# A change to a kernel

A Trainium2 kernel in raw Bass. Each change is traced through the code before it is run; then its result is given, and at the end why.

## The inputs

From the reference program:

~~~python
D_MODEL = 1024
BATCH = 1
SEQ = 512
DEPTH = 2
PLE_DIM = 256
N_EVEN = (DEPTH + 1) // 2
N_ODD = DEPTH // 2
DA_HEADS = 4
DA_HEAD_DIM = 64
DA_V_DIM = 2 * DA_HEAD_DIM
DA_QK_WIDTH = DA_HEADS * 2 * DA_HEAD_DIM
DA_WIDTH = DA_HEADS * DA_V_DIM
HG_HEADS = 4
HG_KDIM = 128
HG_VDIM = 128
HG_KWIDTH = HG_HEADS * HG_KDIM
HG_WIDTH = HG_HEADS * HG_VDIM
HG_CHUNK = 64
DL_HEADS = 16
DL_HEAD_DIM = D_MODEL // DL_HEADS
DL_PAIRS = ((128, 1), (512, 4), (2048, 16))
FFN_DIM = 4 * D_MODEL
ROPE_THETA = 500000.0
ROT_DIM = 64 // 4
ALPHA = (2 * DEPTH) ** 0.25
BETA = (8 * DEPTH) ** -0.25
LN_EPS = 1e-5
Q_BLOCK = 128
DEPTH_2 = 1
GRID_W = 64
N_MEM = 256
EPS = 1e-6
ATT_HEADS = 8
ATT_KV_HEADS = 2
ATT_HEAD_DIM = 64
ATT_WIDTH = ATT_HEADS * ATT_HEAD_DIM
KV_WIDTH = ATT_KV_HEADS * ATT_HEAD_DIM
ROPE_THETA_2 = 10000.0
SGU_GROUPS = 4
SGU_WIDTH = 512
SGU_GROUP_CH = SGU_WIDTH // SGU_GROUPS
SGU_CHUNK = 128
IN_COLS = ATT_WIDTH + 2 * KV_WIDTH + 2 * SGU_WIDTH + 2 * D_MODEL
TOP_K = 2
def setup_inputs(seed=0):
    out = dict(first_inputs(seed))
    for name, value in second_inputs(seed + 1).items():
        if name != "x":
            out[name + "_2"] = value
    return out
def setup_inputs(seed=0):
    import zlib
    import numpy as np
    out = dict(_drawn_inputs(seed))
    spreads = {}
    factors = {'da_lambda': 7.727,
     'da_subln_g': 7.756,
     'hg_lb_logits': 8.0,
     'hg_norm_g': 7.515,
     'ple_norm_g': 3.038,
     'g_q_2': 8.0,
     'g_k_2': 5.934,
     'sgu_ln_b_2': 5.336,
     'g_cross_2': 3.749,
     'g_mem_2': 2.675,
     'b_rg_2': 35.388,
     'b_re_2': 39.403}
    for name, (base, spread) in spreads.items():
        noise = np.random.default_rng([zlib.crc32(name.encode()), seed]).standard_normal(out[name].shape)
        drawn = base * np.exp(spread * noise) if base else spread * noise
        out[name] = __import__('jax').numpy.asarray(drawn.astype(out[name].dtype))
    for name, factor in factors.items():
        out[name] = (out[name] * factor).astype(out[name].dtype)
    return out
~~~

## The kernel

This version passes the check below. Parts that the changes do not touch are left out, as marked.

~~~python
import itertools
import numpy as np
import concourse.bass as bass
from concourse import mybir
from contextlib import ExitStack
F32 = mybir.dt.float32
F32R = mybir.dt.float32r
U32 = mybir.dt.uint32
ACT = mybir.ActivationFunctionType
ALU = mybir.AluOpType
AX = mybir.AxisListType
P = 128
S = 512
NT = S // P
# ... lines 15 to 23 left out
HALF = 512
# ... lines 25 to 30 left out
C_IDENT = 0
C_CAUSAL = C_IDENT + P
# ... lines 33 to 84 left out
        self.after = None
# ... lines 86 to 92 left out
        self.before = []
# ... lines 94 to 122 left out
class Steps:
    def __init__(self, eng, sem):
        self.eng, self.sem, self.n, self.i, self.stride = eng, sem, 0, None, 0
    def mark(self, ins):
        self.n += 1
        ins.then_inc(self.sem, 1)
        return self.n
    def wait(self, n=None):
        self.eng.wait_ge(self.sem, at(self.n if n is None else n, self.stride, self.i))
    def do(self, ins):
        self.mark(ins)
        self.wait()
# ... lines 135 to 139 left out
def bass_two_blocks(nc, t, consts, route_consts, tokens, slot_y, out):
    ctx = ExitStack()
    with ctx:
# ... lines 143 to 145 left out
        def sem(name):
            if name not in sems:
                sems[name] = ctx.enter_context(nc.semaphore(name.replace(".", "_")))
            return sems[name]
# ... lines 150 to 156 left out
        spare = sb("spare", [P, 2 * 8 * S])
# ... lines 158 to 161 left out
        stat = sb("stat", [P, 160])
# ... lines 163 to 190 left out
        banks = ctx.enter_context(nc.psum_tensor("bank", [P, 8, HALF], F32))
        bank = [banks[:, b, :] for b in range(8)]
# ... lines 193 to 199 left out
        ident = cst[:, C_IDENT:C_IDENT + P]
# ... lines 201 to 214 left out
        nlam = small[:, 680:681]
        lam_t = small[:, 682:684]
        eps1, eps2 = small[:, 684:685], small[:, 685:686]
        row_sum = small[:, 712:720].rearrange("p (s c) -> p s c", c=2)
        sums = small[:, 748:764].rearrange("p (s c) -> p s c", c=2)
        inverse = small[:, 732:748].rearrange("p (h s c) -> p h s c", h=2, c=2)
        neg_max = small[:, 720:728].rearrange("p (s c) -> p s c", c=2)
        inv_sum = small[:, 728:732].rearrange("p (s c) -> p s c", c=2)
# ... lines 223 to 225 left out
        sd = stat[:, 64:96]
        rs = stat[:, 96:128]
        ms = stat[:, 128:160]
# ... lines 229 to 267 left out
        tail0 = tail_groups(0, t["ev_w_out"][0], 0)
        tail0[0][0].srcs = [tail0[0][0].srcs[j] for j in (2, 3, 0, 1)]
        tail0[0][0].chunks = [4, 6, 0, 2]
# ... lines 271 to 349 left out
        d_probs, d_pt, d_o = area(14336, 3, 2, S), area(10240, 2, 2, S), area(12288, NT, HALF)
# ... lines 351 to 375 left out
        for name, k in (("x", 8), ("mix0b", 4), ("mix0a", 4), ("p0", 2), ("ln1_0", 8), ("ln2_0", 8), ("x1", 8),
                        ("p1", 2), ("ln1_1", 8), ("ln2_1", 8), ("m2", 8), ("sgu", 4), ("merged", 8),
# ... lines 378 to 386 left out
        un = Count()
        for name, k in (("diff", 16), ("dilated", 32), ("gqa", 16), ("cross", 8)):
            un.add(name, k)
# ... lines 390 to 392 left out
        def toks_of(tile):
            return slice(tile * P, (tile + 1) * P)
# ... lines 395 to 399 left out
        class Step:
            def __init__(self, scores, keys, mask, values, out):
                self.scores, self.keys, self.mask, self.values, self.out = scores, keys, mask, values, out
                self.dv = values[0][0].shape[-1]
        def pair(qt, kt, hp, i, keys, k_at):
            return [(qt[rows_of(c), hp, toks_of(i)], kt[rows_of(c), k_at, 0:keys]) for c in range(2)]
        diff_steps = [Step(pair(d_qt, d_kt, h, i, (i + 1) * P, h), (i + 1) * P, strip(C_CAUSAL, i),
# ... lines 407 to 415 left out
        cross_steps = [Step([(c_qt[:, h, toks_of(i + c)], c_kt[:, h, :]) for c in range(2)], N_MEM, None,
# ... lines 417 to 419 left out
        tr_chunks = {"p0": 2, "p1": 2, "sgu": 4, "mem": 4, "mix0b": 4, "mix0a": 4}
# ... lines 421 to 423 left out
        qt_bank = {name: 4 * (g.g % 2) for name, g in (("q0", m0_q), ("k0", m0_k), *(
            (f"qk{k}", g) for k, g in enumerate(m1_qk)), ("q2", m2_q), ("kv2", m2_kv))}
        follows = {"x": m0_hf}
        ahead = {"mix0a": tail0[0][1], "p0": tail0[0][1], "p1": tail1[0][1], "mem": m2_out[1]}
# ... lines 428 to 433 left out
        seam = {"ln1_0": Seam(tail0[0][1].g, tail0[1][0], False), "ln2_0": Seam(tail0[3][0].g - 1, tail0[3][0]),
                "x1": Seam(tail0[3][1].g, m1_qk[0]),
# ... lines 436 to 442 left out
                return bank[ahead[name].set0 + c]
            return bank[(4 * (follows[name].g % 2) + c) % 8] if name in follows else bank[c]
        for name, g in follows.items():
            g.after = name
        for name, v in seam.items():
            if v.after:
                v.after.after = name
        ot_chunks = {"dilated": 8, "gqa": 4, "cross": 4}
        pair_start = {"dilated": 0, "gqa": 8}
# ... lines 452 to 457 stand in the diff
        slots_y = slot_y.rearrange("(t p) d -> t p d", p=P)
        def of_tile(step, base, t_, i):
            return at(step * t_ + base, 2 * step, i)
        def moved(name, t_, i):
            return sem(f"{name}{t_ % 2}"), at(16 * (t_ // 2 + 1), 16, i)
        @block.sync
        def _(sp):
            def load(g, i=None):
                for j, piece in enumerate(g.srcs):
# ... lines 467 to 471 left out
            sp.dma_start(ident, consts[:, C_IDENT:C_IDENT + P]).then_inc(sem("ident_in"), 16)
# ... lines 473 to 486 left out
            tail(tail0)
# ... lines 488 to 499 left out
            def load_pieces(g, expert, i=None):
                for j, piece in enumerate(g.srcs):
# ... lines 502 to 532 left out
        def _(pool):
# ... lines 534 to 548 left out
            def tail(layer, mixer):
                pool.wait_ge(sem("at_out"), un.start[mixer])
# ... lines 551 to 594 left out
        def _(act):
# ... lines 596 to 598 left out
            def split(n, i, dn):
# ... lines 600 to 604 left out
                nc.scalar.copy(w_h[:, n % SLOTS, :], raw_of(n)).then_inc(sem("w_hi"), 1)
# ... lines 606 to 622 left out
            def attention(name, steps, probs, pt, ot_dst=None, extra=None):
                s0, n = un.start[name], len(steps)
                per = n // ot_chunks.get(name, 1)
                def exps(k):
                    w = steps[k]
                    if k >= 4:
                        act.wait_ge(sem("at_out"), s0 + k - 3)
                    if w.mask is None and k >= 3:
                        act.wait_ge(sem("at_trans"), s0 + k - 2)
                    for c in range(2):
                        p = probs[:, k % 3, c, 0:w.keys]
                        act.wait_ge(sem("at_max"), 2 * (s0 + k) + c + 1)
                        nc.scalar.activation(p, p if w.mask is not None else bank[2 * (k % 2) + c][:, 0:w.keys], ACT.Exp,
                                             scale=1.0 if w.mask is None else -1.0, bias=neg_max[:, k % 4, c:c + 1],
                                             accum_out=row_sum[:, k % 4, c:c + 1]).then_inc(sem("at_prob"), 1)
                def copy_pt(k):
                    w = steps[k]
                    act.wait_ge(sem("at_trans"), s0 + k + 1)
                    if k >= 2:
                        act.wait_ge(sem("at_values"), s0 + k - 1)
                    nc.scalar.copy(pt[:, k % 2, :, 0:w.keys], banks[:, T_BANK:T_BANK + 2, 0:w.keys])\
                        .then_inc(sem("at_ptcopy"), 1)
                def out_chunk(hp):
                    act.wait_ge(sem("ot_done"), hp + 1)
                    nc.scalar.copy(ot_dst[0][:, hp, :], bank[O_BANK][:, :]).then_inc(sem("ot_hi"), 1)
                for k in range(n + OT_LAG + 1):
                    if TRANS <= k < n + TRANS:
                        copy_pt(k - TRANS)
                    if k < n:
                        exps(k)
                    if ot_dst is not None and k >= OT_LAG and (k - OT_LAG) % per == per - 1:
                        out_chunk((k - OT_LAG) // per)
                    if extra:
                        extra(k)
            def pairs(name, steps, probs, pt, work):
                s0, n, h0, o0 = un.start[name], len(steps), pair_start[name], ot.start[name]
                def exps(k):
# ... lines 660 to 662 left out
                    if w.mask is None and k >= 3:
                        act.wait_ge(sem("at_trans"), s0 + k - 2)
                    for c in range(2):
                        p = probs[:, k % 3, c, 0:w.keys]
                        act.wait_ge(sem("at_max"), 2 * (s0 + k) + c + 1)
                        nc.scalar.activation(p, p if w.mask is not None else bank[2 * (k % 2) + c][:, 0:w.keys], ACT.Exp,
                                             scale=1.0 if w.mask is None else -1.0, bias=neg_max[:, k % 4, c:c + 1],
                                             accum_out=sums[:, k % 8, c:c + 1]).then_inc(sem("at_prob"), 1)
                for k in range(n + OT_LAG):
                    if TRANS <= k < n + TRANS:
                        t_, w = k - TRANS, steps[k - TRANS]
                        act.wait_ge(sem("at_trans"), s0 + t_ + 1)
                        if t_ >= 2:
                            act.wait_ge(sem("at_values"), s0 + t_ - 1)
                        nc.scalar.copy(pt[:, t_ % 2, :, 0:w.keys], banks[:, T_BANK:T_BANK + 2, 0:w.keys])\
                            .then_inc(sem("at_ptcopy"), 1)
                    if k < n:
                        exps(k)
                    if k >= 7 and k % 4 == 3:
                        hp = (k - 7) // 4
                        act.wait_ge(sem("at_out"), s0 + 4 * hp + 4)
                        nc.scalar.copy(xt_or(name)[0][:, hp, :], work[:, 2, :]).then_inc(sem("ot_hi"), 1)
# ... lines 685 to 689 left out
            def root(name, dst, src_ap, scale, bias):
                act.wait_ge(sem(name + ".stat"), 1)
                nc.scalar.activation(dst, src_ap, ACT.Sqrt, bias=bias, scale=scale).then_inc(sem(name + ".root"), 1)
            def tile_root(name, i, col=0):
                act.wait_ge(sem(name + ".stat"), i + 1)
                nc.scalar.activation(sd[:, col + i:col + i + 1], mv[:, i, 1:2], ACT.Sqrt, bias=eps1)\
                    .then_inc(sem(name + ".root"), 1)
            def square_tile(name, src_ap, i, ready, junk=JUNK):
                act.wait_ge(*ready)
                own.do(nc.scalar.activation(junk, src_ap, ACT.Square, accum_out=ms[:, i:i + 1]))
                nc.scalar.activation(sd[:, i:i + 1], ms[:, i:i + 1], ACT.Sqrt, scale=1.0 / D, bias=eps2)\
                    .then_inc(sem(name + ".root"), 1)
            def square_sums(name, src_v, tiles, waits, junk=JUNK, c=0):
                for i in range(c, c + tiles):
# ... lines 704 to 706 left out
                    nc.scalar.activation(sd[:, i:i + 1], ms[:, i:i + 1], ACT.Sqrt, scale=1.0 / D,
                                         bias=eps1 if name.startswith("e") else eps2).then_inc(sem(name + ".root"), 1)
            def tail(layer, groups):
# ... lines 710 to 745 left out
                for i in range(NT):
                    act.wait_ge(sem("src_ready"), src.start[ln1] + i + 1)
                    nc.scalar.activation(Y[:, i, :], X[:, i, :], ACT.Copy, scale=ALPHA).then_inc(sem(f"y_{layer}"), 1)
                square_sums(f"e{layer}", E_, NT, lambda i: [(sem("freed_by_act"), plan.freed[proj[1].g][1] - 3 + i)], c=8)
                hid0 = layer * NQ * HID
                def ffn_up(g, i):
                    split_for(g, i)
                    for m in range(4):
# ... lines 754 to 760 left out
                        nc.scalar.copy(ht_h[:, h, :], slot).then_inc(sem("hid_hi"), 1)
# ... lines 762 to 823 left out
            own.do(nc.scalar.activation(lam_t, small[:, 740:742], ACT.Exp))
# ... lines 825 to 836 left out
            def decayed(h):
                act.wait_ge(sem("hg.d"), h + 1)
                nc.scalar.activation(QD, DMID, ACT.Exp).then_inc(sem("hg.e"), 1)
                nc.scalar.activation(KD, DMID, ACT.Exp, scale=-1.0).then_inc(sem("hg.e"), 1)
                nc.scalar.activation(EB, SGF[:, h, :], ACT.Exp).then_inc(sem("hg.e"), 1)
                nc.scalar.activation(KE, DEND, ACT.Exp).then_inc(sem("hg.e"), 1)
            def take(g, dst):
                for i in range(NT):
                    act.wait_ge(sem("bank_full"), g.b + i + 1)
                    nc.scalar.copy(dst[:, i, :], bank[g.set0 + i][:, :]).then_inc(sem("freed_by_act"), 1)
# ... lines 847 to 853 left out
                split(g.n + LOOK, None, 0)
                decayed(h)
                split_rest(g)
                take(g, dst)
            queries("q0", d_qt, 4, 0.125)
            queries("k0", d_kt, 4)
            root("hg", sd[:, 0:16], ms[:, 0:16], 1.0 / P, eps1)
            def hgrn_chunk(k):
                if k in (9, 11, 13, 15):
# ... lines 863 to 870 stand in the diff
                split_rest(g) if k == 0 else split_for(g)
                if 1 <= k <= 4:
                    dst = l_qt if k <= 2 else l_kt
                    queries(f"qk{k - 1}", dst[:, 4 * ((k - 1) % 2):4 * ((k - 1) % 2) + 4, :], 4,
                            0.125 if k <= 2 else 1.0)
            pairs("dilated", dilated_steps, l_probs, l_pt, l_work)
            tail(1, tail1)
            split_rest(m2_q)
            root("q", sd[:, 0:32], ms[:, 0:32], 1.0 / 64, eps2)
            split_for(m2_kv)
            split(m2_su.n + LOOK, None, 0)
            root("k", sd[:, 0:8], ms[:, 0:8], 1.0 / 64, eps2)
# ... lines 883 to 889 left out
            root("sgu", sd[:, 0:NT], mv[:, :, 1], 1.0, eps2)
# ... lines 891 to 893 left out
            nc.scalar.copy(ws_t.rearrange("p g q -> p (g q)"), bank[7][:, :]).then_inc(sem("ws_t"), 1)
            transposed("sgu", HT)
            pairs("gqa", gqa_steps, g_probs, g_pt, g_work)
            for k, g in enumerate(m2_gates):
# ... lines 898 to 914 left out
            for c in range(4):
                act.wait_ge(sem("tr_done"), tr.start["mem"] + c + 1)
                nc.scalar.copy(ht_h[:, 2 * c:2 * c + 2, 0:N_MEM], tr_bank("mem", c).rearrange("p (c k) -> p c k", c=2))\
# ... lines 918 to 939 left out
            def take(g, dst, scale, n):
                for m in range(4):
                    act.wait_ge(sem("bank_full"), g.b + m + 1)
                    nc.scalar.activation(dst[:, m, :], bank[g.set0 + m][:, 0:n], ACT.Copy, scale=scale)\
# ... lines 944 to 948 left out
            attention("cross", cross_steps, c_probs, c_pt, XT)
# ... lines 950 to 958 left out
            nc.scalar.copy(rt_h[:, :, :], rt_raw[:, :, :]).then_inc(sem("rt_hi"), 1)
            act.wait_ge(sem("rt_mm"), 1)
            nc.scalar.copy(gated[0:20, :], bank[7][0:20, :]).then_inc(sem("rt_rows"), 1)
            act.wait_ge(sem("rt.g"), 1)
            nc.scalar.activation(r_tmp[:, 16:32], r_tmp[:, 0:16], ACT.Exp).then_inc(sem("rt.exp"), 1)
            act.wait_ge(sem("rt.e"), 1)
            nc.scalar.activation(r_tmp[:, 36:40], r_tmp[:, 32:36], ACT.Exp).then_inc(sem("rt.exp"), 1)
# ... lines 966 to 1025 left out
        def _(dve):
            own = Steps(dve, sem("dve_step"))
            V = nc.vector
            def tell(sem_, n=1):
                own.wait()
                dve.sem_inc(sem_, n)
# ... lines 1032 to 1060 left out
            def layer_norm_stats(name, src_v, halves, done=0):
# ... lines 1062 to 1067 left out
                tell(sem(name + ".stat"))
            def layer_norm_apply(name, src_v, dst, gain, bias, sd_ap):
                dve.wait_ge(sem(name + ".root"), 1)
# ... lines 1071 to 1076 left out
            def rms_apply(name, src_v, dst, gain, tiles, signal, c=0):
                for i in range(tiles):
                    dve.wait_ge(sem(name + ".root"), i + 1)
# ... lines 1080 to 1082 left out
            def lo_tile(name, i):
                for half in range(2):
                    dve.wait_ge(sem("tr_hi"), tr.start[name] + 2 * i + half + 1)
                    chunks = slice(4 * half, 4 * half + 4)
                    V.tensor_tensor(xt_l[:, chunks, toks_of(i)], tile_bank(name, i, half).rearrange("p (c s) -> p c s", c=4),
                                    xt_h[:, chunks, toks_of(i)].bitcast(F32), ALU.subtract).then_inc(sem("tr_lo"), 1)
            def tile_stats(name, g_k, i):
                dve.wait_ge(sem("bank_free"), plan.freed[g_k][1] - 3 + i)
                own.do(V.bn_stats(bn[:, i, 1, :], Y[:, i, HALF:D]))
                V.bn_aggr(mv[:, i, :], bn[:, i, :, :].rearrange("p a s -> p (a s)")).then_inc(sem(name + ".stat"), 1)
            def tile_norm(name, i, col=0):
                dve.wait_ge(sem(name + ".root"), i + 1)
# ... lines 1095 to 1098 left out
            def tile_rms(name, src_ap, dst, gain, i):
                dve.wait_ge(sem(name + ".root"), i + 1)
# ... lines 1101 to 1103 left out
            def head_norm(name, v, sq, gain, factor, other, heads, width):
                own.do(V.tensor_tensor(sq, v, v, ALU.mult))
                own.do(V.tensor_reduce(ms[:, 0:heads], sq, AX.X, ALU.add))
                tell(sem(name + ".stat"))
                dve.wait_ge(sem(name + ".root"), 1)
                own.do(V.reciprocal(rs[:, 0:heads], sd[:, 0:heads]))
# ... lines 1110 to 1114 left out
            def rotate(x1, x2, c, s, shape, temps, out1, out2, name):
                c, s = c.to_broadcast(shape), s.to_broadcast(shape)
                for tmp, a, b in zip(temps, (x1, x2, x1, x2), (c, s, s, c)):
                    own.mark(V.tensor_tensor(tmp, a, b, ALU.mult))
                own.wait()
                for (o1, o2) in zip(out1, out2):
                    own.mark(V.tensor_tensor(o1, temps[0], temps[1], ALU.subtract))
                    own.mark(V.tensor_tensor(o2, temps[2], temps[3], ALU.add))
                own.wait()
            def rope_heads(g, stage, tmp0, last):
# ... lines 1125 to 1132 left out
                tell(sem("roped"))
            def row_max(s0, k, w, probs):
                if w.mask is None:
                    dve.wait_ge(sem("at_scores"), 2 * (s0 + k) + 2)
                    V.tensor_reduce(neg_max[:, k % 4, :], banks[:, 2 * (k % 2):2 * (k % 2) + 2, 0:w.keys], AX.X, ALU.max,
                                    negate=True).then_inc(sem("at_max"), 2)
                    return
                if k >= 3:
                    dve.wait_ge(sem("at_trans"), s0 + k - 2)
                for c in range(2):
                    dve.wait_ge(sem("at_scores"), 2 * (s0 + k) + c + 1)
                    V.tensor_tensor_reduce(out=probs[:, k % 3, c, 0:w.keys], in0=bank[2 * (k % 2) + c][:, 0:w.keys],
                                           in1=w.mask, scale=-1.0, scalar=3e38, op0=ALU.add, op1=ALU.min,
                                           accum_out=neg_max[:, k % 4, c:c + 1]).then_inc(sem("at_max"), 1)
            def attention(name, steps, probs, finish, ot_dst=None, extra=None):
                s0, n = un.start[name], len(steps)
                per = n // ot_chunks.get(name, 1)
                def output(k):
                    dve.wait_ge(sem("at_values"), s0 + k + 1)
                    own.do(V.reciprocal(inv_sum[:, k % 2, :], row_sum[:, k % 4, :]))
                    if ot_dst is not None and k % per == 0 and k // per >= 2:
                        dve.wait_ge(sem("ot_done"), k // per - 1)
                    finish(k, steps[k], inv_sum[:, k % 2, :])
                for k in range(n + OT_LAG + 1):
                    if k < n:
                        row_max(s0, k, steps[k], probs)
                    if VALUES <= k < n + VALUES:
                        output(k - VALUES)
                    if ot_dst is not None and k >= OT_LAG and (k - OT_LAG) % per == per - 1:
                        hp = (k - OT_LAG) // per
                        dve.wait_ge(sem("ot_hi"), ot.start[name] + hp + 1)
                        V.tensor_tensor(ot_dst[1][:, hp, :], bank[O_BANK][:, :],
                                        ot_dst[0][:, hp, :].bitcast(F32), ALU.subtract).then_inc(sem("ot_lo"), 1)
                    if extra:
                        extra(k)
            def pairs(name, steps, probs, work):
                s0, n, h0, o0 = un.start[name], len(steps), pair_start[name], ot.start[name]
                for k in range(n + OT_LAG):
                    if k < n:
                        row_max(s0, k, steps[k], probs)
                    if k % 4 == 0 and k:
                        hp = k // 4 - 1
                        dve.wait_ge(sem("at_prob"), 2 * (s0 + k))
                        if hp:
                            dve.wait_ge(sem("at_spread"), h0 + hp)
                        inv = inverse[:, hp % 2, :, :]
                        own.do(V.reciprocal(inv, sums[:, 4 * (hp % 2):4 * (hp % 2) + 4, :]))
                        V.tensor_copy(work[:, 0, :].rearrange("p (s c d) -> p s c d", s=4, c=2),
                                      inv.unsqueeze(3).to_broadcast([P, 4, 2, 64])).then_inc(sem("at_inv"), 1)
# ... lines 1182 to 1186 left out
                    if k >= 6 and k % 4 == 2:
                        hp = (k - 6) // 4
                        dve.wait_ge(sem("at_spread"), h0 + hp + 1)
                        own.do(V.tensor_copy(work[:, 1, :], bank[B_BANK][:, :]))
                        dve.wait_ge(sem("at_values"), s0 + 4 * hp + 4)
                        V.tensor_tensor(work[:, 2, :], bank[V_BANK][:, :], work[:, 1, :], ALU.mult)\
                            .then_inc(sem("at_out"), 4)
            squares = itertools.cycle(spare[:, 7168 + P * k:7168 + P * (k + 1)] for k in range(8))
            def square_sum(v, col):
                own.mark(V.tensor_tensor_reduce(out=next(squares), in0=v, in1=v, scale=1.0, scalar=0.0, op0=ALU.mult,
                                                op1=ALU.add, accum_out=ms[:, col:col + 1]))
            def scaled(k, w, inv):
# ... lines 1199 to 1211 stand in the diff
                def residual(k, i):
                    g, cols = outp[k], slice(k * HALF, (k + 1) * HALF)
                    V.scalar_tensor_tensor(Y[:, i, cols], X[:, i, cols], ALPHA, full(g, i)[:, :], ALU.mult, ALU.add)\
                        .then_inc(sem("bank_free"), 1)
                n = outp[0].n + LOOK
                if layer:
                    split(n, None, 0)
                split(n + 1, None, 0)
                if layer == 0:
# ... lines 1221 to 1356 left out
            for a in range(2):
                own.do(V.tensor_tensor_reduce(out=area(12288, 64), in0=lam_in[:, 2 * a, :], in1=lam_in[:, 2 * a + 1, :],
                                              scale=1.0, scalar=0.0, op0=ALU.mult, op1=ALU.add,
                                              accum_out=small[:, 740 + a:741 + a]))
# ... lines 1361 to 1379 left out
            for h in range(4):
                dve.wait_ge(sem("hg.ln"), h + 1)
                own.mark(V.tensor_tensor_scan(SGF[:, h, :], RESET, LF[:, h, :], 0.0, ALU.mult, ALU.add))
            own.wait()
            for m in (AM, QA, QB):
                own.mark(V.memset(m, 0.0))
# ... lines 1386 to 1390 left out
            def decays(h):
                b = by_chunk(SGF[:, h, :])
                own.mark(V.tensor_tensor(by_chunk(DMID), b, b[:, :, 31:32].to_broadcast(chunks), ALU.subtract))
                V.tensor_tensor(by_chunk(DEND), b[:, :, 63:64].to_broadcast(chunks), b, ALU.subtract)\
                    .then_inc(sem("hg.d"), 1)
            def operands(h):
                own.wait()
                dve.wait_ge(sem("hg.e"), 4 * h + 4)
                own.mark(V.tensor_tensor(QD, QD, HQ[:, h, :], ALU.mult))
                V.tensor_tensor(KD, KD, HF[:, h, :], ALU.mult).then_inc(sem("hg.qk"), 1)
                V.tensor_tensor(KE, KE, HF[:, h, :], ALU.mult).then_inc(sem("hg.ke"), 1)
                own.mark(V.tensor_tensor(by_pair(QA, 0), by_pair(HQ[:, h, :], 0), by_pair(EB, 0), ALU.mult))
                own.mark(V.tensor_tensor(by_pair(QB, 1), by_pair(HQ[:, h, :], 1), by_pair(EB, 1), ALU.mult))
            def masked(h):
                dve.wait_ge(sem("hg.a"), h + 1)
                pair = cst[:, C_PAIR:C_PAIR + P].bitcast(U32).unsqueeze(1).to_broadcast([P, NT, P])
                own.mark(V.copy_predicated(AM.rearrange("p (t s) -> p t s", s=P), pair,
# ... lines 1408 to 1410 left out
            def states(h):
                dve.wait_ge(sem("hg.ds"), h + 1)
                own.do(V.tensor_copy(STATE[:, 1, :], bank[6][:, 0:P]))
                for c in range(1, 7):
                    decay = EB[:, c * HG_CHUNK + 63:c * HG_CHUNK + 64]
                    own.do(V.scalar_tensor_tensor(STATE[:, c + 1, :], STATE[:, c, :], decay,
                                                  bank[6 + c % 2][:, toks_of(c // 2)],
                                                  ALU.mult, ALU.add))
                tell(sem("hg.state"))
            def head_out(h):
                dve.wait_ge(sem("hg.o"), h + 1)
                own.do(V.tensor_copy(HI[:, :, h * P:(h + 1) * P], bank[4][:, :].rearrange("p (t v) -> p t v", v=P)))
                for i in range(NT):
                    square_sum(HI[:, i, h * P:(h + 1) * P], 4 * i + h)
            def rope(g, stage):
# ... lines 1426 to 1430 left out
                tell(sem("roped"))
# ... lines 1432 to 1435 left out
            for h, g in enumerate((m0_hg, m0_q, m0_k, m0_v)):
                if h:
# ... lines 1438 to 1440 left out
                    if h == 1:
                        heads_g = HG.rearrange("p t (h d) -> p (t h) d", d=P)
                        dve.wait_ge(sem("bank_free"), plan.freed[m0_hg.g][1])
                        own.mark(V.tensor_tensor(heads_g, heads_g, hg_g.unsqueeze(1).to_broadcast([P, 16, P]), ALU.mult))
# ... lines 1445 to 1461 left out
            dve.sem_inc(sem("hg.stat"), 1)
            def hgrn_norm(k):
                if k == 1:
                    dve.wait_ge(sem("hg.root"), 1)
                    own.do(V.reciprocal(rs[:, 0:16], sd[:, 0:16]))
                if 2 <= k < 6:
                    i = k - 2
                    for h in range(4):
                        hv = slice(h * P, (h + 1) * P)
                        ins = V.scalar_tensor_tensor(HI[:, i, hv], HI[:, i, hv], rs[:, 4 * i + h:4 * i + h + 1],
                                                     HG[:, i, hv], ALU.mult, ALU.mult)
                    ins.then_inc(sem("src_ready"), 1)
                if k in (9, 11, 13, 15):
                    c = (k - 9) // 2
# ... lines 1476 to 1483 stand in the diff
            for i in range(NT):
                for h in range(4):
                    hv, col = slice(h * P, (h + 1) * P), 16 + 4 * i + h
                    ins = V.scalar_tensor_tensor(d_o[:, i, hv], d_o[:, i, hv], rs[:, col:col + 1], sub_g, ALU.mult, ALU.mult)
                ins.then_inc(sem("src_ready"), 1)
            tail(0, tail0)
            for k, g in enumerate(m1_qk):
                split_for(g) if k else split_rest(g)
                rope_heads(g, l_stage, 14336, f"qk{k - 1}" if k else None)
            for k, g in enumerate(m1_v):
# ... lines 1494 to 1509 left out
            tell(sem("roped"))
# ... lines 1511 to 1513 left out
            for i in range(NT):
                ps = full(m2_kv, i)
                own.mark(V.tensor_copy(kst[:, i, :], ps[:, 0:P]))
# ... lines 1517 to 1525 left out
            tell(sem("roped"))
# ... lines 1527 to 1531 left out
            dve.wait_ge(sem("sgu.root"), 1)
            own.do(V.reciprocal(rs[:, 0:NT], sd[:, 0:NT]))
            for i in range(NT):
                own.mark(V.tensor_scalar(SV[:, i, :], SV[:, i, :], mv[:, i, 0:1], rs[:, i:i + 1],
# ... lines 1536 to 1541 left out
            for i in range(NT):
                dve.wait_ge(sem("sgu_mm"), i + 1)
                for g in range(4):
                    cols = slice(g * P, (g + 1) * P)
                    ins = V.scalar_tensor_tensor(SU[:, i, cols], bank[i][:, cols], b_s[:, g:g + 1], SU[:, i, cols],
# ... lines 1547 to 1554 left out
            for k, g in enumerate(m2_att):
# ... lines 1556 to 1648 left out
            def best(v, m, shifted, key, one_hot, signal=None):
                own.do(V.tensor_reduce(m, v, AX.X, ALU.max))
                ins = V.tensor_tensor(shifted, v, m.unsqueeze(2).to_broadcast(wide), ALU.subtract)
# ... lines 1652 to 1687 left out
            tell(sem("chosen"))
# ... lines 1689 to 1725 left out
            tell(sem("placed"))
# ... lines 1727 to 1787 left out
        def _(pe):
            T = nc.tensor
# ... lines 1790 to 1856 left out
            def transpose(name, src_tile, tiles=NT, waits=()):
                chunks = tr_chunks.get(name, 8)
                for i in range(tiles):
                    for s_, v_ in waits[i]:
                        pe.wait_ge(s_, v_)
                    for c in range(chunks):
                        mm = T.transpose(tr_bank(name, c)[:, toks_of(i)], src_tile(i, c), ident)
                        if i == tiles - 1:
                            mm.then_inc(sem("tr_done"), 1)
                if name not in follows and name not in ahead:
                    pe.wait_ge(sem("tr_lo"), tr.start[name] + chunks)
# ... lines 1868 to 1886 left out
            def scores(s0, k, w):
                for c, (q, key) in enumerate(w.scores):
                    if k >= 2:
                        pe.wait_ge(sem("at_prob" if w.mask is None else "at_max"), 2 * (s0 + k - 2) + c + 1)
                    T.matmul(bank[2 * (k % 2) + c][:, 0:w.keys], q, key, start=True, stop=True)\
                        .then_inc(sem("at_scores"), 1)
            def trans(s0, k, w, probs):
                if k >= 1:
                    pe.wait_ge(sem("at_ptcopy"), s0 + k)
                for c in range(2):
                    pe.wait_ge(sem("at_prob"), 2 * (s0 + k) + c + 1)
                    for b in range(w.keys // P):
                        mm = T.transpose(bank[T_BANK + c][:, toks_of(b)], probs[:, k % 3, c, toks_of(b)], ident)
                mm.then_inc(sem("at_trans"), 1)
            def attention(name, steps, probs, pt, ot_src=None, warm=None, extra=None):
                s0, n = un.start[name], len(steps)
                per = n // ot_chunks.get(name, 1)
                def values(k):
                    w = steps[k]
                    pe.wait_ge(sem("at_ptcopy"), s0 + k + 1)
                    if k >= 1:
                        pe.wait_ge(sem("at_out"), s0 + k)
                    for c in range(2):
                        for b, v in enumerate(w.values[c]):
                            mm = T.matmul(bank[V_BANK][:, c * w.dv:(c + 1) * w.dv], pt[:, k % 2, c, toks_of(b)], v,
                                          start=b == 0, stop=b == len(w.values[c]) - 1)
                    mm.then_inc(sem("at_values"), 1)
                for k in range(n + OT_LAG + 1):
                    if k < n:
                        scores(s0, k, steps[k])
                    if k == 3 and warm is not None:
                        keep_busy(warm, 16, O_BANK)
                    if TRANS <= k < n + TRANS:
                        trans(s0, k - TRANS, steps[k - TRANS], probs)
                    if VALUES <= k < n + VALUES:
                        values(k - VALUES)
                    if ot_src is not None and k >= OT_LAG and (k - OT_LAG) % per == per - 1:
                        hp = (k - OT_LAG) // per
                        pe.wait_ge(sem("at_out"), s0 + per * (hp + 1))
                        if hp >= 1:
                            pe.wait_ge(sem("ot_lo"), ot.start[name] + hp)
                        for i in range(NT):
                            mm = T.transpose(bank[O_BANK][:, toks_of(i)], ot_src[:, hp % 2, i, :], ident)
                        mm.then_inc(sem("ot_done"), 1)
                    if extra:
                        extra(k)
                pe.wait_ge(sem("at_out"), s0 + n)
                if ot_src is not None:
                    pe.wait_ge(sem("ot_lo"), ot.start[name] + ot_chunks[name])
            def pairs(name, steps, probs, pt, work, warm):
                s0, n, h0 = un.start[name], len(steps), pair_start[name]
                for k in range(n + VALUES):
# ... lines 1939 to 1945 left out
                    if k >= VALUES:
                        v_, w = k - VALUES, steps[k - VALUES]
                        pe.wait_ge(sem("at_ptcopy"), s0 + v_ + 1)
                        if v_ % 4 == 0 and v_:
                            pe.wait_ge(sem("at_out"), s0 + v_)
                        for b in range(w.keys // P):
                            for c in range(2):
                                mm = T.matmul(bank[V_BANK][rows_of(c), toks_of(v_ % 4)], w.values[c][b],
                                              pt[:, v_ % 2, c, toks_of(b)], start=b == 0, stop=b == w.keys // P - 1)
                        mm.then_inc(sem("at_values"), 1)
                    if k % 4 == 1 and k >= 5:
                        hp = (k - 5) // 4
                        pe.wait_ge(sem("at_inv"), h0 + hp + 1)
                        if hp:
                            pe.wait_ge(sem("at_out"), s0 + 4 * hp)
                        for i in range(4):
                            mm = T.transpose(bank[B_BANK][:, toks_of(i)], work[:, 0, toks_of(i)], ident)
                        mm.then_inc(sem("at_spread"), 1)
                pe.wait_ge(sem("at_out"), s0 + n)
# ... lines 1965 to 1997 left out
            def hgrn_scores(h):
# ... lines 1999 to 2001 left out
                for i in range(NT):
                    mm = T.matmul(bank[4][:, toks_of(i)], KD[:, toks_of(i)], QD[:, toks_of(i)], start=True, stop=True)
                mm.then_inc(sem("hg.a"), 1)
                pe.wait_ge(sem("hg.ke"), h + 1)
                for i in range(NT):
                    mm = T.transpose(bank[5][:, toks_of(i)], KE[:, toks_of(i)], ident)
                mm.then_inc(sem("hg.kt"), 1)
            def hgrn_states(h):
                pe.wait_ge(sem("freed_by_act"), plan.freed[m0_hi.g][1])
                pe.wait_ge(sem("hg.ket"), h + 1)
                for c in range(7):
                    rows = slice(64 * (c % 2), 64 * (c % 2) + 64)
                    mm = T.matmul(bank[6 + c % 2][:, toks_of(c // 2)], KET[rows, toks_of(c // 2)],
                                  HI[rows, c // 2, h * P:(h + 1) * P], start=True, stop=True)
                mm.then_inc(sem("hg.ds"), 1)
            def hgrn_out(h):
                hv = slice(h * P, (h + 1) * P)
                pe.wait_ge(sem("hg.state"), h + 1)
                for i in range(NT):
                    o = bank[4][:, toks_of(i)]
                    T.matmul(o, AM[:, toks_of(i)], HI[:, i, hv], start=True, stop=False)
                    if i:
                        T.matmul(o, QA[:, toks_of(i)], STATE[:, 2 * i, :], start=False, stop=False)
                    mm = T.matmul(o, QB[:, toks_of(i)], STATE[:, 2 * i + 1, :], start=False, stop=True)
                mm.then_inc(sem("hg.o"), 1)
            for h, g in enumerate((m0_hg, m0_q, m0_k, m0_v)):
# ... lines 2028 to 2032 left out
            query_chunks("k0", tiles_of(k_stage), 4)
            copied("k0", 4)
            def hgrn_transposed(k):
                if k in (8, 10, 12, 14):
                    c = (k - 8) // 2
                    if c:
                        pe.wait_ge(sem("tr_lo"), tr.start["mix0b"] + c)
                    else:
                        pe.wait_ge(sem("src_ready"), src.start["mix0b"] + NT)
# ... lines 2042 to 2048 stand in the diff
            for k, g in enumerate(seq):
                if k:
                    product(g)
                if 1 <= k <= 4:
                    query_chunks(f"qk{k - 1}", tiles_of(l_stage), 4)
                    copied(f"qk{k - 1}", 4)
            all_free(seq[-1].g)
            pairs("dilated", dilated_steps, l_probs, l_pt, l_work, tail1[0][0])
# ... lines 2057 to 2065 left out
            for g in range(4):
                mm = T.transpose(bank[7][:, toks_of(g)], ws_in[:, g, :], ident)
# ... lines 2068 to 2070 left out
            for i in range(NT):
                for g in range(4):
                    mm = T.matmul(bank[i][:, toks_of(g)], ws_t[:, g, :], SV[:, i, toks_of(g)], start=True, stop=True)
# ... lines 2074 to 2081 left out
            def memory_transposed():
                pe.wait_ge(sem("tr_lo"), tr.start["merged"] + 8)
                for i in range(2):
                    pe.wait_ge(sem("src_ready"), src.start["mem"] + i + 1)
                    for c in range(8):
                        mm = T.transpose(tr_bank("mem", c // 2)[:, c % 2 * N_MEM + i * P:c % 2 * N_MEM + (i + 1) * P],
                                         MEM[:, i, c * P:(c + 1) * P], ident)
# ... lines 2089 to 2098 left out
            attention("cross", cross_steps, c_probs, c_pt, c_ot)
# ... lines 2100 to 2106 left out
            for c in range(8):
                for p, (a, b) in enumerate(((xt_h, rt_h), (xt_h, rt_l), (xt_l, rt_h))):
                    mm = T.matmul(bank[7][0:20, :], b[:, c, :], a[:, c, :], start=c == p == 0, stop=c == 7 and p == 2)
            mm.then_inc(sem("rt_mm"), 1)
            pe.wait_ge(sem("rt_rows"), 1)
            for i in range(NT):
                mm = T.transpose(bank[6][:, i * 20:(i + 1) * 20], gated[0:20, toks_of(i)], ident[0:20, 0:20])
# ... lines 2114 to 2117 left out
            T.matmul(bank[7][:, 64:80], ones[:, :], summed[:, NT, :], start=True, stop=True)
            T.matmul(bank[7][:, 0:64], ones[:, :], summed[:, 0:NT, :].rearrange(flat), start=True, stop=False)
            T.matmul(bank[7][:, 0:64], rc[:, R_BEFORE:R_BEFORE + P], choice[:, 2, :, :].rearrange(flat),
                     start=False, stop=True).then_inc(sem("ranked"), 1)
            pe.wait_ge(sem("placed"), 1)
            for j in range(2 * NT):
                mm = T.matmul(bank[7][:, 128:128 + ALL_TILES], in_place[:, j, :], in_tile[:, j, :],
                              start=j == 0, stop=j == 2 * NT - 1)
            mm.then_inc(sem("numbered"), 1)
            def slots_transposed(t_, i=None):
                pe.wait_ge(*moved("slot_in", t_, i))
                for half in range(2):
                    if t_:
                        pe.wait_ge(sem("m_xlo"), of_tile(2, half - 1, t_, i))
                    for c in range(4):
                        pair = slot_in[:, t_ % 2, (2 * half + c // 2) * 2 * P:(2 * half + c // 2 + 1) * 2 * P]
                        mm = T.transpose(bank[5 + half][:, toks_of(c)],
                                         pair.rearrange("p (f c) -> p c f", c=2)[:, c % 2, :], ident)
                    mm.then_inc(sem("m_xtrans"), 1)
            def hidden_transposed(t_, i=None):
                pe.wait_ge(sem("m_val"), of_tile(1, 1, t_, i))
                for c in range(4):
                    mm = T.transpose(bank[2][:, toks_of(c)], value_[:, toks_of(c)], ident)
# ... lines 2141 to 2227 left out
~~~

## The check

Each version is built for the chip and then run in the instruction-level simulator with its race detector on. The run must end, and the outputs must be finite and agree with the reference within bounds. A version can fail by a data race, a semaphore race, a deadlock, NaN or inf, wrong values, a read of memory that it has not written, or a refusal by the build. The simulator fills memory that was never written with NaN and refuses most reads of bytes that still belong to an earlier tile.

## Change 1, to the kernel above

~~~diff
--- before.py
+++ after.py
@@ -452,6 +452,7 @@
         B_BANK = 7
         TRANS, VALUES = 2, 3
         OT_LAG = 4
+        OUTPUT = 3
         T_BANK, V_BANK, O_BANK = 4, 6, 7
         def row(v):
             return v.rearrange("(o n) -> o n", o=1).partition_broadcast(P) if len(v.shape) == 1 else v
@@ -863,8 +864,33 @@
                     c = (k - 9) // 2
                     act.wait_ge(sem("tr_done"), tr.start["mix0b"] + c + 1)
                     nc.scalar.copy(xt_h[:, 4 + c, :], bank[O_BANK][:, :]).then_inc(sem("tr_hi"), 1)
-            attention("diff", diff_steps, d_probs, d_pt, extra=hgrn_chunk)
-            root("sub", sd[:, 16:32], ms[:, 16:32], 1.0 / P, eps1)
+            def differences():
+                n = len(diff_steps)
+                for k in range(n + OUTPUT):
+                    if k >= OUTPUT:
+                        u = k - OUTPUT
+                        col = 16 + 4 * (u % NT) + u // NT
+                        act.wait_ge(sem("at_values"), u + 1)
+                        nc.scalar.activation(spare[:, 7168 + P * (u % 8):7168 + P * (u % 8 + 1)], bank[V_BANK][:, 0:P],
+                                             ACT.Square, accum_out=ms[:, col:col + 1]).then_inc(sem("at_square"), 1)
+                    if TRANS <= k < n + TRANS:
+                        t_, w = k - TRANS, diff_steps[k - TRANS]
+                        act.wait_ge(sem("at_trans"), t_ + 1)
+                        if t_ >= 2:
+                            act.wait_ge(sem("at_values"), t_ - 1)
+                        nc.scalar.copy(d_pt[:, t_ % 2, 0, 0:w.keys], bank[T_BANK + t_ % 2][:, 0:w.keys])\
+                            .then_inc(sem("at_ptcopy"), 1)
+                    if k < n:
+                        for c in range(2):
+                            p = d_probs[:, k % 3, c, 0:diff_steps[k].keys]
+                            act.wait_ge(sem("at_max"), 2 * k + c + 1)
+                            nc.scalar.activation(p, p, ACT.Exp, scale=-1.0, bias=neg_max[:, k % 4, c:c + 1],
+                                                 accum_out=row_sum[:, k % 4, c:c + 1]).then_inc(sem("at_prob"), 1)
+                    hgrn_chunk(k)
+            differences()
+            act.wait_ge(sem("at_square"), len(diff_steps))
+            nc.scalar.activation(sd[:, 16:32], ms[:, 16:32], ACT.Sqrt, bias=eps1, scale=1.0 / P)\
+                .then_inc(sem("sub.root"), 1)
             tail(0, tail0)
             seq = (*m1_qk, *m1_v)
             for k, g in enumerate(seq):
@@ -1199,13 +1225,24 @@
                 V.tensor_tensor(w.out.rearrange("p (c d) -> p c d", c=2),
                                 bank[V_BANK][:, 0:2 * w.dv].rearrange("p (c d) -> p c d", c=2),
                                 inv.unsqueeze(2).to_broadcast([P, 2, w.dv]), ALU.mult).then_inc(sem("at_out"), 1)
-            def difference(k, w, inv):
-                own.mark(V.tensor_tensor(inv[:, 1:2], inv[:, 1:2], nlam, ALU.mult))
-                own.do(V.tensor_scalar(w.out, bank[V_BANK][:, 0:P], inv[:, 0:1], None, ALU.mult))
-                V.scalar_tensor_tensor(w.out, bank[V_BANK][:, P:2 * P], inv[:, 1:2], w.out, ALU.mult, ALU.add)\
-                    .then_inc(sem("at_out"), 1)
-                dve.wait_ge(sem("at_out"), un.start["diff"] + k + 1)
-                square_sum(w.out, 16 + 4 * (k % NT) + k // NT)
+            def differences():
+                n = len(diff_steps)
+                for k in range(n + OUTPUT):
+                    if k < n:
+                        row_max(0, k, diff_steps[k], d_probs)
+                    if k >= OUTPUT:
+                        u = k - OUTPUT
+                        dve.wait_ge(sem("at_values"), u + 1)
+                        V.tensor_copy(diff_steps[u].out, bank[V_BANK][:, 0:P]).then_inc(sem("at_out"), 1)
+                    if 1 <= k <= n:
+                        c = k - 1
+                        p0, p1 = (d_probs[:, c % 3, b, 0:diff_steps[c].keys] for b in range(2))
+                        inv = inv_sum[:, c % 2, :]
+                        dve.wait_ge(sem("at_prob"), 2 * c + 2)
+                        own.do(V.reciprocal(inv, row_sum[:, c % 4, :]))
+                        own.do(V.tensor_scalar(p1, p1, inv[:, 1:2], nlam, ALU.mult, ALU.mult))
+                        V.scalar_tensor_tensor(p0, p0, inv[:, 0:1], p1, ALU.mult, ALU.add).then_inc(sem("at_mixed"), 1)
+                    hgrn_norm(k)
             def tail(layer, groups):
                 outp, ffn, proj, gate = groups
                 ln1, ln2 = f"ln1_{layer}", f"ln2_{layer}"
@@ -1476,8 +1513,7 @@
                     dve.wait_ge(sem("tr_hi"), tr.start["mix0b"] + c + 1)
                     V.tensor_tensor(xt_l[:, 4 + c, :], bank[O_BANK][:, :], xt_h[:, 4 + c, :].bitcast(F32), ALU.subtract)\
                         .then_inc(sem("tr_lo"), 1)
-            attention("diff", diff_steps, d_probs, difference, extra=hgrn_norm)
-            tell(sem("sub.stat"))
+            differences()
             split(tail0[0][0].n + LOOK, None, 0)
             dve.wait_ge(sem("sub.root"), 1)
             own.do(V.reciprocal(rs[:, 16:32], sd[:, 16:32]))
@@ -2042,7 +2078,34 @@
                     for i in range(NT):
                         mm = T.transpose(bank[O_BANK][:, toks_of(i)], HI[:, i, c * P:(c + 1) * P], ident)
                     mm.then_inc(sem("tr_done"), 1)
-            attention("diff", diff_steps, d_probs, d_pt, warm=tail0[0][0], extra=hgrn_transposed)
+            def differences():
+                n = len(diff_steps)
+                for k in range(n + OUTPUT):
+                    if k < n:
+                        scores(0, k, diff_steps[k])
+                    if k >= OUTPUT:
+                        u, w = k - OUTPUT, diff_steps[k - OUTPUT]
+                        pe.wait_ge(sem("at_ptcopy"), u + 1)
+                        if u:
+                            pe.wait_ge(sem("at_out"), u)
+                            pe.wait_ge(sem("at_square"), u)
+                        for b, v in enumerate(w.values[0]):
+                            mm = T.matmul(bank[V_BANK][:, 0:P], d_pt[:, u % 2, 0, toks_of(b)], v,
+                                          start=b == 0, stop=b == len(w.values[0]) - 1)
+                        mm.then_inc(sem("at_values"), 1)
+                    if TRANS <= k < n + TRANS:
+                        t_ = k - TRANS
+                        pe.wait_ge(sem("at_mixed"), t_ + 1)
+                        if t_ >= 2:
+                            pe.wait_ge(sem("at_ptcopy"), t_ - 1)
+                        for b in range(diff_steps[t_].keys // P):
+                            mm = T.transpose(bank[T_BANK + t_ % 2][:, toks_of(b)], d_probs[:, t_ % 3, 0, toks_of(b)],
+                                             ident)
+                        mm.then_inc(sem("at_trans"), 1)
+                    hgrn_transposed(k)
+                pe.wait_ge(sem("at_out"), n)
+                pe.wait_ge(sem("at_square"), n)
+            differences()
             tail(0, tail0)
             seq = (*m1_qk, *m1_v)
             product(seq[0], tiles=True, then={(0, 1): seam_tile("x1", X, 2), (1, 1): seam_tile("x1", X, 3)})
~~~

### Trace

1. Inventory, in diff order.
- Constants: `OUTPUT = 3` is new.
- ACT: `attention("diff")` and `root("sub")` go. A new `differences()` squares bank 6 into `spare[:, 7168+...]` and `ms`, copies bank 4 or 5 to `d_pt[:, t%2, 0]`, and runs the exps. It adds `at_square`; `sub.root` is now written directly.
- DVE: `difference` goes. The new loop does `row_max`, a copy of bank 6 to `d_o`, and a mix in `d_probs` using `inv_sum` and `nlam`, with `at_mixed`.
- DVE: `tell(sem("sub.stat"))` goes.
- PE: the new loop does scores, values from one mixed matrix, and transposes to bank 4+t%2. `keep_busy` on bank 7 goes.

2. Arithmetic. The old result was `V0*inv0 + V1*inv1*nlam`. The new one makes `p1 = p1*inv1*nlam`, then `p0 = p0*inv0 + p1`, and multiplies by `w.values[0]`. This is equal only if both maps share V. The line building `values` for diff is left out. The reference names one `DA_V_DIM` = 128 per head and the old code used columns 0:P and P:2P, which fits a differential head with one V. The two pointer scalars are both in F32 `small`, so they share a dtype. Both tensor inputs of `scalar_tensor_tensor` start at partition 0, so no quadrant differs.

3. Counts. `un.start["diff"]` is 0 with 16 units. Scores gives `at_scores` 32, `row_max` gives `at_max` 32, exps give `at_prob` 32, and `at_trans`, `at_ptcopy`, `at_values`, `at_out` reach 16. Dilated starts at 16, as before. `at_square` and `at_mixed` each have one incrementing engine. `sub.stat` loses its increment together with its only wait, inside `root`.

4. Does the interleaving deadlock?
- Trip 0: PE scores 0, DVE row_max 0, ACT exps 0.
- Trip 1: DVE mixes c=0 after `at_prob` 2.
- Trip 2: PE transposes 0 after `at_mixed` 1, and ACT copies 0 after `at_trans` 1.
- Trip 3: row_max 3 needs `at_trans` 1, met in PE trip 2. PE values 0 needs `at_ptcopy` 1. ACT squares and DVE copies after `at_values` 1.
- Trip 10: PE values 7 needs `at_out` 7 and `at_square` 7, both from trip 9. Transpose 8 needs `at_mixed` 9, from DVE trip 9, and `at_ptcopy` 7.
- Trip 18: values 15 needs `at_ptcopy` 16, which ACT gives in trip 17.

PE trip k rests only on trips k-1 of the others, or on row_max k-2. There is no cycle.

5. The hooks fire at k up to 15, below 19 trips. PE at k=10 waits for `tr_lo` at `tr.start["mix0b"]` + 1, which DVE gives at k=9 after ACT at k=9, after PE at k=8. That closes. Bank 7 is first written at k=8 behind `src_ready`, which DVE signals in trips 2 to 5, after its earlier state reads. The removed warm-up produced no result.

6. Can `d_probs` slot k%3 be overwritten early? row_max k waits `at_trans >= k-2`. That transpose k-3 waited `at_mixed` k-2, so the PE read of p0 and the DVE read of p1 are both over.

7. The old exps wait on `at_out` protected `row_sum[:, k%4]`. Exp k now waits `at_max` of k, which follows `at_trans` k-2, hence `at_mixed` k-2, hence reciprocal k-3. The slot's old reader, reciprocal k-4, is earlier still. For `neg_max`, DVE waits `at_prob` 2c+2 one trip later, well before slot reuse four steps on.

8. `inv_sum[:, c%2]`: reciprocal c must follow mix c-2. In trip c+1, row_max waits `at_trans >= c-1`, giving `at_mixed` c-1. The last, c=15 in trip 16, has no row_max, but the copy of u=13 waits `at_values` 14, which implies `at_mixed` 14. This covers the tail.

9. `d_pt[:, t%2]` is rewritten after `at_values >= t-1`, the finish of values t-2. Bank 4+t%2 is rewritten after `at_ptcopy >= t-1`, the copy of t-2. Transposes cover exactly `w.keys` columns (128 to 512), and the copy and matmuls read those same columns, so nothing unwritten is read.

10. The square outputs rotate over 8 slots of 128: 7168 to 8192, the end of `spare`. Square u waits `at_values` u+1, behind `at_square` u, so all earlier squares are complete. Against DVE `square_sum` from `head_out`: DVE's `own.do` reciprocal waits all marked steps before `at_mixed` 1, and ACT squares only after that. Column 16+4*(u%4)+u//4 matches the former one, covering 16 to 31. The final Sqrt waits `at_square` 16.

11. Does the later DVE read of `d_o` see copy 15? `sub.root` proves the squares but not copy 15. The old code waited on `at_out`. Now `own.do(V.reciprocal(rs[:, 16:32]...))` stands between copy and read: the reciprocal is issued after the copy on a strict FIFO engine and its completion is awaited. The same signalling is used when only the last of four HI writes increments `src_ready`. Closed on in-order completion.

12. Pool waits on `at_out` in `tail`. Previously `at_out` 16 also preceded the last square's write to `spare`, so it carried no promise about that square. It still follows all PE reads of `d_pt` and every mix. Later PE use of bank 6 is behind `at_out` 16 and `at_square` 16.

13. Bank 6 itself: ACT's Square and DVE's `tensor_copy` both read columns 0:P once `at_values` u+1 arrives, with nothing between them. The Trainium skill, PSUM page, says two different engines on one bank and quadrant collide, reads against reads included. On silicon this is a real exposure. For the simulator, two reads have no conflicting write, and the values are unaffected. Whether its detector counts read against read as a bank conflict is not shown. Writes by PE are ordered against both readers.

14. Weighing. No deadlock, stale slot or wrong column emerges. The riskiest access is the paired read of bank 6; its writer side is closed by `pe.wait_ge(sem("at_square"), u)` beside the `at_out` wait. The forecast is a pass, with the chief doubt being a bank conflict reported between ACT and DVE.

Verdict before the run: it passes the check (chance of passing: 66 in 100).

### Result

The version failed with a data race.

~~~text
PsumBankConflict: PSUM bank conflict (core 0): DVE READ(bank) and the earlier Activation READ(bank) both use PSUM bank 6, partitions 0-31, and nothing orders them: the earlier instruction is Activation instruction #107 and engine DVE is only synchronized with Activation instructions through #104.
Prior Instruction I-1630 : ACT Activation wait:S[at_values]>=1 out=[dt.float32@spare_set+7168:[[8192, 128], [1, 128]], dt.float32@stat_set+144:[[160, 128], [1, 1]]] in=[dt.float32@bank_set+3072:[[4096, 128], [1, 128]], 0, 1, 0] func=ActivationFunctionType.Square  update:S[at_square]++1
Current Instruction I-4546 : DVE TensorCopy wait:S[at_values]>=1 out=[dt.float32@arena_set+12288:[[17408, 128], [1, 128]]] in=[dt.float32@bank_set+3072:[[4096, 128], [1, 128]]]  update:S[at_out]++1
~~~

## Trying a fix

Step 13 found it: Activation's `ACT.Square` (#107) and DVE's `V.tensor_copy` both read PSUM bank 6 on `at_values` >= 1, while DVE knows Activation only through #104. A repair can order the pair; DVE waiting for `at_square` u + 1 does so and makes `at_out` imply the square.

~~~diff
--- before.py
+++ after.py
@@ -1234,4 +1234,5 @@
                         u = k - OUTPUT
                         dve.wait_ge(sem("at_values"), u + 1)
+                        dve.wait_ge(sem("at_square"), u + 1)
                         V.tensor_copy(diff_steps[u].out, bank[V_BANK][:, 0:P]).then_inc(sem("at_out"), 1)
                     if 1 <= k <= n:
~~~

Square u now completes before copy u, and PE rewrites bank 6 only after both. The new wait makes no cycle: square u opens Activation's trip u + 3 and needs only PE's values u, which rest on `at_out` u and `at_ptcopy` u + 1 from earlier trips. Counts stay at 16. Waits on `at_out` now cover the writes to `spare` too. What remains is a hidden conflict in left-out users of `spare`, `d_o` or the banks, a modest risk. Chance of passing: 85 in 100.

The patched version passed the check.

The run confirms that DVE's wait for `at_square` orders the two reads; the patched version was not run on a chip. It cures the fault and gives up the overlap of square u with copy u. The forecast says values u rest on `at_out` u and `at_ptcopy` u + 1; PE also executes `pe.wait_ge(sem("at_square"), u)`, likewise met a trip earlier. That wait is now implied by `at_out`, so by this reasoning it could go; a version without it was not run.

## Why change 1 failed

The deciding rule is in the Trainium skill's PSUM page: two engines on one bank and quadrant need an order, reads against reads included. In the passing kernel DVE alone read bank 6 here, and its `square_sum(w.out, ...)` read the SBUF result. By that page, overlapping reads on a chip raise `PSUM_COLLISION` and mostly return wrong data, so a chip run of the failing version is exposed to harm (not run).

The trace in hindsight. Step 13 met the exact pair and cited the right rule, then set it aside: "For the simulator, two reads have no conflicting write, and the values are unaffected." It leaned, untested, on a detector that needs a write, although its next sentence granted that this was not shown. On a chip the second half does not hold where the reads overlap, since the page it had just cited reports wrong data from colliding reads.

Step 14 named a bank conflict between ACT and DVE as its chief doubt, but all it offered in defence of this access is that its "writer side" is closed by `pe.wait_ge(sem("at_square"), u)`, which says nothing about ACT against DVE.

Recounted, the semaphore values in steps 3 to 10 hold, and the patched version, which adds one wait and no increment, passed. The fault was found but not allowed to decide the forecast.

To carry over. When a change gives a second engine a read of a PSUM tile, check for an order between the two readers, by one semaphore or by a chain of waits, as well as between each reader and the writer. A shared wait on the producer releases both at once, and two engines' reads of one bank and quadrant with nothing to order them are a conflict.
